# A change to a kernel

A Trainium2 kernel in Tile. Each change is traced through the code before it is run; then its result is given, and at the end why.

## The inputs

From the reference program:

~~~python
D_MODEL = 1024
BATCH = 1
SEQ = 256
DEPTH = 2
HG_HEADS = 4
HG_DK = 128
HG_DV = 128
HG_WIDTH = HG_HEADS * HG_DV
HG_CHUNK = 64
DA_HEADS = 4
DA_HEAD_DIM = 64
DA_V_DIM = 2 * DA_HEAD_DIM
DA_WIDTH = DA_HEADS * DA_V_DIM
Q_BLOCK = 128
D_FF = 2816
N_EXPERTS = 8
TOP_K = 2
D_FF_EXPERT = 3584
N_DENSE = (DEPTH + 1) // 2
N_MOE = DEPTH // 2
ADA_CHUNKS = 6
EPS = 1e-6
IN_SIZES = (HG_HEADS * HG_DK, HG_HEADS * HG_DK, HG_WIDTH, HG_WIDTH,
            DA_HEADS * 2 * DA_HEAD_DIM, DA_HEADS * 2 * DA_HEAD_DIM, DA_WIDTH,
            D_MODEL, D_MODEL)
D_IN = sum(IN_SIZES)
kernel_name = "hybrid_hgrn2_diffattn_moe_adaln"
_drawn_inputs = setup_inputs
def setup_inputs(seed: int = 0) -> dict:
    key = jax.random.key(seed)
    ks = jax.random.split(key, 24)
    f32 = jnp.float32
    D = D_MODEL
    def nrm(k, shape, scale):
        return jax.random.normal(k, shape, f32) * scale
    def gain(k, shape):
        return 1.0 + 0.05 * jax.random.normal(k, shape, f32)
    return {
        "x": nrm(ks[0], (BATCH, SEQ, D), 1.0),
        "c": nrm(ks[1], (BATCH, D), 1.0),
        "ada_w": nrm(ks[2], (DEPTH, D, ADA_CHUNKS * D), 0.5 * D ** -0.5),
        "ada_b": nrm(ks[3], (DEPTH, ADA_CHUNKS * D), 0.02),
        "norm_mix_g": gain(ks[4], (DEPTH, D)),
        "norm_ffn_g": gain(ks[5], (DEPTH, D)),
        "w_in": nrm(ks[6], (DEPTH, D, D_IN), D ** -0.5),
        "hgrn_lb_logits": nrm(ks[7], (DEPTH, HG_HEADS * HG_DK), 0.5),
        "hgrn_norm_g": gain(ks[8], (DEPTH, HG_DV)),
        "da_qnorm_g": gain(ks[9], (DEPTH, DA_HEAD_DIM)),
        "da_knorm_g": gain(ks[10], (DEPTH, DA_HEAD_DIM)),
        "da_lambda": nrm(ks[11], (DEPTH, 4, DA_HEAD_DIM), 0.1),
        "da_subln_g": gain(ks[12], (DEPTH, DA_V_DIM)),
        "w_branch_a": nrm(ks[13], (DEPTH, HG_WIDTH, D), HG_WIDTH ** -0.5),
        "w_branch_b": nrm(ks[14], (DEPTH, DA_WIDTH, D), DA_WIDTH ** -0.5),
        "w_out": nrm(ks[15], (DEPTH, D, D), D ** -0.5),
        "ffn_w1": nrm(ks[16], (N_DENSE, D, D_FF), D ** -0.5),
        "ffn_w3": nrm(ks[17], (N_DENSE, D, D_FF), D ** -0.5),
        "ffn_w2": nrm(ks[18], (N_DENSE, D_FF, D), D_FF ** -0.5),
        "moe_router": nrm(ks[19], (N_MOE, D, N_EXPERTS), D ** -0.5),
        "moe_w1": nrm(ks[20], (N_MOE, N_EXPERTS, D, D_FF_EXPERT), D ** -0.5),
        "moe_w3": nrm(ks[21], (N_MOE, N_EXPERTS, D, D_FF_EXPERT), D ** -0.5),
        "moe_w2": nrm(ks[22], (N_MOE, N_EXPERTS, D_FF_EXPERT, D), D_FF_EXPERT ** -0.5),
    }
def setup_inputs(seed=0):
    import zlib
    import numpy as np
    out = dict(_drawn_inputs(seed))
    spreads = {}
    factors = {'hgrn_norm_g': 4.492,
     'da_qnorm_g': 5.262,
     'da_knorm_g': 4.406,
     'da_lambda': 2.669,
     'da_subln_g': 4.607}
    for name, (base, spread) in spreads.items():
        noise = np.random.default_rng([zlib.crc32(name.encode()), seed]).standard_normal(out[name].shape)
        drawn = base * np.exp(spread * noise) if base else spread * noise
        out[name] = __import__('jax').numpy.asarray(drawn.astype(out[name].dtype))
    for name, factor in factors.items():
        out[name] = (out[name] * factor).astype(out[name].dtype)
    return out
~~~

## The kernel

This version passes the check below. Parts that the changes do not touch are left out, as marked.

~~~python
import math
from contextlib import ExitStack, contextmanager
import concourse.bass as bass
import concourse.tile as tile
from concourse import mybir
from concourse._compat import with_exitstack
F32 = mybir.dt.float32
F32R = mybir.dt.float32r
U8 = mybir.dt.uint8
U32 = mybir.dt.uint32
I32 = mybir.dt.int32
AF = mybir.ActivationFunctionType
ALU = mybir.AluOpType
AX = mybir.AxisListType
P = 128
D = 1024
S = 256
NT = S // P
KD = D // P
DEPTH = 2
HEADS = 4
HD = 64
DFF = 2816
DFE = 3584
NE = 8
EPS = 1e-6
# ... lines 27 to 39 stand in the diff
                 ffn_w2, moe_router, moe_w1, moe_w3, moe_w2, k_ident, k_alibi, k_levels, k_upper, k_iota,
                 out, upto=99):
    nc = tc.nc
    v_, s_, g_, t_ = nc.vector, nc.scalar, nc.gpsimd, nc.tensor
    PSUM = bass.MemoryType.PSUM
    const = ctx.enter_context(tc.tile_pool(name="const", bufs=1))
    keep = ctx.enter_context(tc.tile_pool(name="keep", bufs=2))
    hp = ctx.enter_context(tc.tile_pool(name="hp", bufs=4))
    rawp = ctx.enter_context(tc.tile_pool(name="rawp", bufs=RAW_BUFS))
# ... lines 49 to 56 stand in the diff
        return f"{s}_{uid[0]}"
    def w4(name, dt=F32, tag="r"):
# ... lines 59 to 65 stand in the diff
    phase = [None, None]
    def at():
        return atp.tile([P, 512], F32, tag="at", name=nm("at"))
    def small(shape, name, dt=F32, bufs=None, pool=None):
        return (pool or phase[0]).tile(shape, dt, tag=name, name=nm(name), **({"bufs": bufs} if bufs else {}))
    @contextmanager
    def new_phase(name):
        with tc.tile_pool(name=nm(name), bufs=2) as pool:
            phase[:] = [pool, name]
# ... lines 75 to 82 stand in the diff
        else:
            nc.sync.dma_start(raw, src)
        return raw
    def fill():
        filling[0] += 1
        if fillers and filling[0] % filling[1] == 0:
            fillers.pop(0)()
    def split(r):
        dims = list(r.shape[1:])
        n = 1
        for d in dims:
            n *= d
        wh = splp.tile([P, 1024], F32R, tag="wh", name=nm("wh"))[:, :n]
        wl = splp.tile([P, 1024], F32R, tag="wl", name=nm("wl"))[:, :n]
        if len(dims) == 2:
            wh, wl = (q.rearrange("p (a b) -> p a b", a=dims[0]) for q in (wh, wl))
        s_.activation(wh, r, AF.Copy)
        v_.tensor_tensor(wl, r, wh.bitcast(F32), op=ALU.subtract)
        return wh, wl
    def cols_src(w, k0, c0, nk, ncols):
        return w[k0 * P:(k0 + nk) * P, c0:c0 + ncols].rearrange("(k p) f -> p k f", p=P)
    def three(ps, xh, xl, wh, wl, first, last, x_is_moving):
        for i, (a, b) in enumerate(((xh, wh), (xh, wl), (xl, wh))):
            lhs, rhs = (b, a) if x_is_moving else (a, b)
            t_.matmul(ps, lhsT=lhs, rhs=rhs, start=first and i == 0, stop=last and i == 2)
    xT = [const.tile([P, 4, S], F32, name=f"xT{h}") for h in range(2)]
    ident = const.tile([P, P], F32, name="ident")
    cT = const.tile([P, KD], F32, name="cT")
    nc.sync.dma_start(cT, c.rearrange("o (p k) -> (o p) k", k=KD))
    first_phase = ExitStack()
    first_phase.enter_context(new_phase("mix"))
    x_in = [w4("x_in", tag="g") for _ in range(NT)]
    rows = const.tile([R_ALL, P], F32, name="rows")
    g_.dma_start(ident, k_ident)
    g_.dma_start(rows[R_MIX:R_MIX + 16, :], norm_mix_g.rearrange("l (k p) -> (l k) p", p=P))
    g_.dma_start(rows[R_FFN:R_FFN + 16, :], norm_ffn_g.rearrange("l (k p) -> (l k) p", p=P))
    g_.dma_start(rows[R_LB:R_LB + 8, :], lb_logits.rearrange("l (k p) -> (l k) p", p=P))
    for r0, src in ((R_QN, qnorm_g), (R_KN, knorm_g)):
        for half in range(2):
            g_.dma_start(rows[r0:r0 + 2, half * HD:(half + 1) * HD], src)
    g_.dma_start(rows[R_SUB:R_SUB + 2, :], subln_g)
    g_.dma_start(rows[R_HN:R_HN + 2, :], hgrn_norm_g)
    ones = const.tile([P, P], F32, name="ones")
    v_.memset(ones, 1.0)
    mhalf = const.tile([P, 16], F32, name="mhalf")
    v_.memset(mhalf, -0.5)
    cs = const.tile([P, KD], F32, name="cs")
    s_.activation(cs, cT, AF.Silu)
    csr = const.tile([P, KD, 32], F32, name="csr")
    v_.tensor_copy(csr, cs.unsqueeze(2).broadcast_to((P, KD, 32)))
    def ada_steps(l, r):
        got = {}
        wv = ada_w[l].rearrange("(p k) f -> k p f", k=KD)
        def first():
            got["bias"] = adb = small([P, 512], "adb", pool=keep, bufs=1)
            nc.sync.dma_start(adb, ada_b[l, r * 2048:(r + 1) * 2048].rearrange("(q f) -> q f", q=4).unsqueeze(1)
                              .broadcast_to((4, 32, 512)))
            got["ps"] = adp.tile([P, 512], F32, tag="ada", name=nm("ada"))
        def step(k):
            if k == 0:
                first()
            raw = load(wv[k, :, r * 2048:(r + 1) * 2048])
            if k == 0:
                got["acc"] = raw
            acc, nd = got["acc"], ADA_DVE[l, r]
            if k == 0 and nd:
                v_.tensor_scalar(acc, raw, cs[:, 0:1], None, op0=ALU.mult)
            elif k < nd:
                v_.scalar_tensor_tensor(acc, raw, cs[:, k:k + 1], acc, op0=ALU.mult, op1=ALU.add)
            if k >= nd - 1:
                lhs, rhs, st = (csr[:, k, :], raw, k == 0) if k >= nd else (ones[:, :32], acc, True)
                for q in range(4):
                    t_.matmul(got["ps"][32 * q:32 * q + 32, :], lhsT=lhs, rhs=rhs[:, q * 512:(q + 1) * 512],
                              start=st, stop=k == KD - 1)
            if k == KD - 1:
                row = small([P, 512], "row", pool=keep, bufs=1)
                v_.tensor_tensor(row, got["ps"], got["bias"], op=ALU.add)
                ps = ms()
                for j in range(4):
                    t_.transpose(ps[:, j * P:(j + 1) * P], row[:, j * P:(j + 1) * P], ident)
                col = const.tile([P, 4, 4], F32, name=nm("col"))
# ... lines 164 to 174 stand in the diff
    def rstd(dst, sq, n, width):
        v_.tensor_scalar(dst, sq, 1.0 / n, EPS, op0=ALU.mult, op1=ALU.add)
        g_.tensor_tensor(dst, dst, mhalf[:, :width], op=ALU.pow)
    def new_sum():
        return small([P, S], "sumsq", pool=keep)
    def add_square(acc, k):
        sq = small([P, S], "sqk", pool=keep) if k else acc
        s_.activation(sq, xT[k // 4][:, k % 4, :], AF.Square)
        if k:
            v_.tensor_tensor(acc, acc, sq, op=ALU.add)
    def norm_rows(acc):
        ps = ms()
        for t in range(NT):
            t_.matmul(ps[:, t:t + 1], lhsT=acc[:, t * P:(t + 1) * P], rhs=ones[:, 0:1], start=True, stop=True)
        r = small([P, NT], "r", pool=keep)
        rstd(r, ps[:, :NT], D, NT)
        diag = small([P, NT, P], "diag", pool=keep, bufs=1)
        rb = ms()
        for t in range(NT):
            v_.tensor_scalar(diag[:, t, :], ident, r[:, t:t + 1], None, op0=ALU.mult)
            t_.matmul(rb[:, t * P:(t + 1) * P], lhsT=ones, rhs=diag[:, t, :], start=True, stop=True)
        return rb
    def norm_T(rb, gain, sc, sh):
        gm = small([P, KD], "gm", pool=keep)
        v_.scalar_tensor_tensor(gm, sc, 1.0, gain, op0=ALU.add, op1=ALU.mult)
        hs, ls = [], []
        for h in range(2):
            hi = w4("hh", F32R, "h").rearrange("p (k t) -> p k t", k=4)
            lo = w4("hl", F32R, "h").rearrange("p (k t) -> p k t", k=4)
            hs.append(hi)
            ls.append(lo)
            for i in range(4):
                k = h * 4 + i
                val = small([P, S], "val", pool=keep, bufs=2)
                v_.scalar_tensor_tensor(val, xT[h][:, i, :], gm[:, k:k + 1], rb[:, :S], op0=ALU.mult, op1=ALU.mult)
                s_.activation(hi[:, i, :], val, AF.Identity, bias=sh[:, k:k + 1])
                v_.scalar_tensor_tensor(lo[:, i, :], val, sh[:, k:k + 1], hi[:, i, :].bitcast(F32),
                                        op0=ALU.add, op1=ALU.subtract)
        return hs, ls
    def proj_T(w, c0, xh, xl, nk, evac, ncols):
        cw = 512 if nk == 4 else 256
        for b0 in range(0, ncols, cw):
            ps = {}
            for k0 in range(0, nk, 8):
                kn = min(8, nk - k0)
                raw = load(cols_src(w, k0, c0 + b0, kn, cw), k=kn)[:, :kn * cw].rearrange("p (k f) -> p k f", k=kn)
                fill()
                uw = cw // 2
                for u in range(2):
                    wh, wl = split(raw[:, :, u * uw:(u + 1) * uw])
                    for g in range(uw // P):
                        gg = (u * uw) // P + g
                        if k0 == 0:
                            ps[gg] = mm()
                        for k in range(kn):
                            kk = k0 + k
# ... lines 231 to 234 left out
    def proj_N(w, c0, xh, xl, evac):
        ps = [mm() for _ in range(NT)]
        for k0 in range(0, KD, 4):
            raw = load(cols_src(w, k0, c0, 4, 512), k=4)
            fill()
            for h in range(2):
                wh, wl = split(raw[:, h * 1024:(h + 1) * 1024])
                for t in range(NT):
                    tok = slice(t * P, (t + 1) * P)
                    for k in range(2):
                        kk = k0 + 2 * h + k
                        fs = slice(k * 512, (k + 1) * 512)
# ... lines 247 to 257 left out
    ada = {}
    steps, ada[0, 0] = ada_steps(0, 0)
# ... lines 260 to 283 left out
    v_.tensor_tensor(lmx, lb0, lb1, op=ALU.max)
# ... lines 285 to 302 left out
    def to_branch(nat, gain, tag, psum):
        hi = heads(w4("oh", F32R, tag))
        lo = heads(w4("ol", F32R, tag))
# ... lines 306 to 323 left out
    def mixer(l, hT):
# ... lines 325 to 374 left out
        v_.tensor_tensor(q, q, f, op=ALU.mult)
        tot = f.rearrange("p h t -> p (h t)")
        more = w4("tot")
        used = 0
# ... lines 379 to 390 left out
        ps = ms()
# ... lines 392 to 429 left out
        for bq in range(NT):
            nk = (bq + 1) * P
            po = ms()
            for hp in range(HEADS // 2):
# ... lines 434 to 452 left out
                for i in range(2):
# ... lines 454 to 457 left out
                    pt = at()
                    for t in range(bq + 1):
                        t_.transpose(pt[:, t * P:(t + 1) * P], pr[:, 0, i, t * P:(t + 1) * P], ident)
                    wT = small([P, S], "wT")
                    s_.activation(wT[:, :nk], pt[:, :nk], AF.Copy)
# ... lines 463 to 466 left out
            v_.tensor_tensor(od[:, bq, :].rearrange("p (h f) -> p h f", h=HEADS), po.rearrange("p (h f) -> p h f", h=HEADS),
                             r.unsqueeze(2).broadcast_to((P, HEADS, P)), op=ALU.mult)
        ob = to_branch([od[:, t, :] for t in range(NT)], gain_s[:, l:l + 1], "a", at)
        gates = []
        for c0 in (C_GA, C_GB):
            parts = []
            for i in range(2):
                gt = heads(w4("gt", tag="g"))
                proj_T(W, c0 + i * 512, xh, xl, KD, lambda g, ps, gt=gt: s_.activation(gt[:, g, :], ps, AF.Tanh, scale=0.5), 512)
                parts.append(gt)
            gates.append(parts)
        yh, yl = [], []
        for i in range(2):
            for wb, oo, gt in ((w_branch_a, oa, gates[0]), (w_branch_b, ob, gates[1])):
                def ev_b(g, ps, gt=gt[i]):
                    v_.scalar_tensor_tensor(gt[:, g, :], gt[:, g, :], 1.0, ps, op0=ALU.add, op1=ALU.mult)
                proj_T(wb[l], i * 512, oo[0], oo[1], HEADS, ev_b, 512)
            a, bb = gates[0][i], gates[1][i]
            hi, lo = heads(w4("yh", F32R, "h")), heads(w4("yl", F32R, "h"))
            v_.tensor_tensor(a, a, bb, op=ALU.add)
            s_.activation(hi, a, AF.Copy, scale=0.5)
            v_.scalar_tensor_tensor(lo.rearrange("p h t -> p (h t)"), a.rearrange("p h t -> p (h t)"), 0.5,
                                    hi.rearrange("p h t -> p (h t)").bitcast(F32), op0=ALU.mult, op1=ALU.subtract)
            yh.append(hi)
            yl.append(lo)
        return yh, yl
    def dense_ffn(hT, l):
        xh, xl = hT
        hh, hl = [], []
        for g0 in range(0, DFF // P, 2):
            if g0 % 4 == 0:
                hh.append(w4("uh", F32R).rearrange("p (g t) -> p g t", g=4))
                hl.append(w4("ul", F32R).rearrange("p (g t) -> p g t", g=4))
            sa = small([P, 2, S], "sa")
            hi, lo = (q[-1][:, g0 % 4:g0 % 4 + 2, :] for q in (hh, hl))
            proj_T(ffn_w1[0], g0 * P, xh, xl, KD, lambda g, ps, sa=sa: s_.activation(sa[:, g, :], ps, AF.Silu), 256)
            def ev_u(g, ps, sa=sa, hi=hi, lo=lo):
                v_.tensor_tensor(sa[:, g, :], sa[:, g, :], ps, op=ALU.mult)
                s_.activation(hi[:, g, :], sa[:, g, :], AF.Copy)
                v_.tensor_tensor(lo[:, g, :], sa[:, g, :], hi[:, g, :].bitcast(F32), op=ALU.subtract)
            proj_T(ffn_w3[0], g0 * P, xh, xl, KD, ev_u, 256)
        acc, ev_x = residual_T(lambda: ada[l, 2]["col"][:, 8:16])
        proj_T(ffn_w2[0], 0, hh, hl, DFF // P, ev_x, D)
        return acc
    def natural(t, j, ps):
        for k in range(4):
            t_.transpose(ps[:, k * P:(k + 1) * P], xT[j][:, k, t * P:(t + 1) * P], ident)
# ... lines 514 to 520 stand in the diff
        rg = small([P, KD, NE], "rg", bufs=1)
        v_.tensor_tensor(rg, router, gm.unsqueeze(2).broadcast_to((P, KD, NE)), op=ALU.mult)
        rsh = small([P, KD, NE], "rsh", bufs=1)
        v_.tensor_tensor(rsh, router, sh.unsqueeze(2).broadcast_to((P, KD, NE)), op=ALU.mult)
        rsum = small([P, NE], "rsum", bufs=1)
        v_.tensor_reduce(rsum, rsh.rearrange("p k e -> p e k"), axis=AX.X, op=ALU.add)
        ps = at()
# ... lines 528 to 545 stand in the diff
            for t in range(NT):
                t_.matmul(lp[t][:, :NE], lhsT=xT[g // 4][:, g % 4, t * P:(t + 1) * P], rhs=rg[:, g, :],
                          start=g == 0, stop=g == KD - 1)
            if g == 3:
                turn(0)
        proj_T(w_out[l], 0, y[0], y[1], KD, ev_r, D)
        for t in range(NT):
            t_.matmul(lp[t][:, NE:NE + 1], lhsT=acc[:, t * P:(t + 1) * P], rhs=ones[:, 0:1], start=True, stop=True)
        turn(1)
        r = small([P, NT], "r", pool=keep)
        for t in range(NT):
            v_.tensor_scalar(r[:, t:t + 1], lp[t][:, NE:NE + 1], 1.0 / D, EPS, op0=ALU.mult, op1=ALU.add)
        g_.tensor_tensor(r, r, mhalf[:, :NT], op=ALU.pow)
        lg = small([P, NT, NE], "lg", bufs=1)
        m8 = small([P, NT, NE], "m8", bufs=1)
        i8 = small([P, NT, NE], "i8", U32, bufs=1)
        for t in range(NT):
            v_.scalar_tensor_tensor(lg[:, t, :], lp[t][:, :NE], r[:, t:t + 1], rc, op0=ALU.mult, op1=ALU.add)
# ... lines 564 to 567 left out
        oh = small([P, NT * 2, NE], "oh", bufs=1)
        v_.tensor_tensor(oh, iota[:, :NE].unsqueeze(1).broadcast_to((P, NT * 2, NE)),
                         fi.rearrange("p t i -> p (t i)").unsqueeze(2).broadcast_to((P, NT * 2, NE)), op=ALU.is_equal)
        ohv = oh.rearrange("p (t i) e -> p t i e", i=2)
        mask = small([P, NT, NE], "mask", bufs=1)
        v_.tensor_tensor(mask, ohv[:, :, 0, :], ohv[:, :, 1, :], op=ALU.add)
        ps = at()
        maskv = mask.rearrange("p t e -> p (t e)")
        t_.matmul(ps[:, 0:16], lhsT=upper, rhs=maskv, start=True, stop=False)
        t_.matmul(ps[:, 8:16], lhsT=ones, rhs=mask[:, 0, :], start=False, stop=True)
        t_.matmul(ps[:, 16:32], lhsT=ones, rhs=maskv, start=True, stop=True)
        posm = small([P, NT, NE], "posm", bufs=1)
        v_.scalar_tensor_tensor(posm.rearrange("p t e -> p (t e)"), ps[:, :16], 1.0, maskv, op0=ALU.add, op1=ALU.mult)
        v_.tensor_scalar(posm, posm, -1.0, None, op0=ALU.add)
        cnt = small([P, NE], "cnt", bufs=1)
        v_.tensor_reduce(cnt, ps[:, 16:32].rearrange("p (t e) -> p e t", t=NT), axis=AX.X, op=ALU.add)
# ... lines 584 to 592 stand in the diff
        s_.activation(dl, dl, AF.Exp)
        v_.tensor_scalar(wt[:, :, 0:1], dl, 1.0, None, op0=ALU.add)
        v_.reciprocal(wt[:, :, 0:1], wt[:, :, 0:1])
        v_.tensor_tensor(wt[:, :, 1:2], wt[:, :, 0:1], dl, op=ALU.mult)
# ... lines 597 to 642 stand in the diff
                                          start=k0 + k == 0, stop=k0 + k == KD - 1)
                    sa = small([P, 512], "sa")
                    s_.activation(sa, pab[0], AF.Silu)
                    v_.tensor_tensor(sa, sa, pab[1], op=ALU.mult)
                    ps = ms()
                    for k in range(4):
                        t_.transpose(ps[:, k * P:(k + 1) * P], sa[:, k * P:(k + 1) * P], ident)
                    uT = small([P, 512], "sa")
# ... lines 651 to 657 stand in the diff
                                      start=kk == 0, stop=kk == DFE // P - 1)
# ... lines 659 to 810 stand in the diff
    def late_constants():
        nc.sync.dma_start(upper, k_upper)
        nc.sync.dma_start(iota, k_iota)
        nc.sync.dma_start(router, moe_router[0].rearrange("(k p) e -> p k e", p=P))
    lams = []
    def lambdas():
        lamv = w4("lamv")
        nc.sync.dma_start(lamv[:, :DEPTH * 4 * HD], da_lambda.rearrange("l f d -> (l f d)").partition_broadcast(P))
        lprod = w4("lprod")[:, :2 * DEPTH * HD].rearrange("p (n d) -> p n d", d=HD)
        lv = lamv[:, :DEPTH * 4 * HD].rearrange("p (n b d) -> p n b d", b=2, d=HD)
        v_.tensor_tensor(lprod, lv[:, :, 0, :], lv[:, :, 1, :], op=ALU.mult)
        lsum = const.tile([P, 2 * DEPTH], F32, name="lsum")
        v_.tensor_reduce(lsum, lprod, axis=AX.X, op=ALU.add)
        lexp = const.tile([P, 2 * DEPTH], F32, name="lexp")
        s_.activation(lexp, lsum, AF.Exp)
        for l in range(DEPTH):
            lam = const.tile([P, 1], F32, name=f"lam{l}")
            v_.tensor_tensor(lam, lexp[:, 2 * l:2 * l + 1], lexp[:, 2 * l + 1:2 * l + 2], op=ALU.subtract)
            v_.tensor_scalar(lam, lam, 0.8 - 0.6 * math.exp(-0.3 * l), None, op0=ALU.add)
            lams.append(lam)
    def queue(*rounds):
        for lr in rounds:
            steps, ada[lr] = ada_steps(*lr)
            fillers.extend(steps)
    for l in range(DEPTH):
        if upto <= 2 * l:
            break
        if l == 0:
            fillers.append(lambdas)
        queue(*QUEUES[2 * l])
        filling[1] = RATES[2 * l]
        col = ada[l, 0]["col"]
        with first_phase if l == 0 else new_phase("mix"):
# ... lines 844 to 849 left out
        def end_of_mixer():
            acc, ev_x = residual_T(lambda: ada[l, 1]["col"][:, 0:8])
            proj_T(w_out[l], 0, y[0], y[1], KD, ev_x, D)
            return acc
        if upto <= 2 * l + 1:
            end_of_mixer()
            break
        if l % 2 == 0:
            with new_phase("ffn"):
                acc = end_of_mixer()
                queue(*QUEUES[2 * l + 1])
                if l == 0:
                    fillers.append(late_constants)
                filling[1] = RATES[2 * l + 1]
                gain = pcol[:, R_FFN + 8 * l:R_FFN + 8 * l + 8]
                sc, sh = ada[l, 2]["col"][:, 0:8], ada[l, 1]["col"][:, 8:16]
                acc = dense_ffn(norm_T(norm_rows(acc), gain, sc, sh), l)
# ... lines 867 to 879 stand in the diff
                    s_.activation(xs[t][:, j * 512:(j + 1) * 512], ps, AF.Copy)
            store(xs)
_INS = ["x", "c", "ada_w", "ada_b", "norm_mix_g", "norm_ffn_g", "w_in", "hgrn_lb_logits", "hgrn_norm_g", "da_qnorm_g",
        "da_knorm_g", "da_lambda", "da_subln_g", "w_branch_a", "w_branch_b", "w_out", "ffn_w1", "ffn_w3", "ffn_w2",
        "moe_router", "moe_w1", "moe_w3", "moe_w2"]
_OUTS = [((1, S, D), "float32")]
def _constants():
    import numpy as np
    i = np.arange(P)
    slopes = np.float32(2.0) ** (-8.0 * np.arange(1, HEADS + 1) / HEADS).astype(np.float32)
    dist = (i[:, None] + P - np.arange(S)[None, :]).astype(np.float32)
    alibi = np.where(dist[:, None, :] >= 0, -slopes[None, :, None] * dist[:, None, :], np.float32(-1e30))
    s, t = i[:, None], i[None, :]
    levels = np.stack([((t > s) & ((s ^ t) >= h) & ((s ^ t) < 2 * h)).reshape(P, -1, 2, h)[:, :, 1, :].reshape(P, HD)
                       for h in LEVELS], axis=1)
    return {
# ... lines 896 to 899 left out
        "k_iota": np.broadcast_to(i.astype(np.float32), (P, P)).copy(),
    }
def kernel(**inputs):
# ... lines 903 to 908 left out
    for name, a in given:
        a = _np.ascontiguousarray(a)
        arrays[f"in_{name}_dram"] = a
        args.append(nc.dram_tensor(f"in_{name}_dram", a.shape, mybir.dt.from_np(a.dtype), kind="ExternalInput").ap())
    for i, (shape, dtype) in enumerate(_OUTS):
        args.append(nc.dram_tensor(f"out_{i}_dram", shape, mybir.dt.from_np(_np.dtype(dtype)), kind="ExternalOutput").ap())
# ... lines 915 to 918 left out
~~~

## The check

Each version is built for the chip and then run in the instruction-level simulator with its race detector on. The run must end, and the outputs must be finite and agree with the reference within bounds. A version can fail by a data race, a semaphore race, a deadlock, NaN or inf, wrong values, a read of memory that it has not written, or a refusal by the build. The simulator fills memory that was never written with NaN and refuses most reads of bytes that still belong to an earlier tile. Tile gives a tile its slot at its first write; tiles of one tag take their slots in the order in which the code first writes them, while other ready work may be reordered; a deadlock over slots is found when the kernel is built. The race detector takes semaphore waits and drains, with what follows from them, as order. Queue order serves between TensorE's matmuls and transposes, except in the row-tile case below; on another engine it does not order a compute instruction's write after an earlier compute instruction's read, whatever the distance. It also counts as data races, when nothing orders them, two engines on one PSUM bank and 32-partition quadrant, reads included; two matmuls from different row tiles of one tiling mode into one bank and quadrant; and two Pool instructions in which different Q7 cores both read or both write the same 16 partitions, the cores being counted from each operand's start partition. A wait on an engine's compute instruction covers its earlier compute instructions. Most reads of SBUF or PSUM bytes last written under another tensor's name are refused, padding included.

## Change 1, to the kernel above

~~~diff
--- before.py
+++ after.py
@@ -27,13 +27,12 @@
 LEVELS = (1, 2, 4, 8, 16, 32, 64)
 C_HQ, C_HF, C_HI, C_HG, C_DQ, C_DK, C_DV, C_GA, C_GB = 0, 512, 1024, 1536, 2048, 2560, 3072, 3584, 4608
 R_MIX, R_FFN, R_LB, R_QN, R_KN, R_SUB, R_HN, R_ALL = 0, 16, 32, 40, 42, 44, 46, 48
-RAW_BUFS, SPLIT_BUFS, MM_BUFS, MS_BUFS = 6, 4, 3, 2
-EARLY = (4, 4)
-OV_AT = 1
+RAW_BUFS, RAW_MORE, SPLIT_BUFS, MM_BUFS, MS_BUFS = 6, 4, 4, 2, 2
+OV_AT = 4
 ADA_DVE = {(0, 0): 0, (0, 1): 0, (0, 2): 0, (1, 0): 8, (1, 1): 8, (1, 2): 8}
 QUEUES = (((0, 1), (0, 2)), ((1, 0), (1, 1)), ((1, 2),), ())
 RATES = (2, 2, 2, 1)
-SLOTS = {"mix": {"r": 7, "a": 6, "g": 4}, "ffn": {"r": 12}, "moe": {"x": 4, "r": 4, "a": 6, "g": 4}}
+SLOTS = {"mix": {"r": 7, "a": 6, "g": 4}, "ffn": {"r": 12}, "moe": {"g": 4}}
 @with_exitstack
 def hybrid_trunk(ctx: ExitStack, tc: tile.TileContext, x, c, ada_w, ada_b, norm_mix_g, norm_ffn_g, w_in, lb_logits,
                  hgrn_norm_g, qnorm_g, knorm_g, da_lambda, subln_g, w_branch_a, w_branch_b, w_out, ffn_w1, ffn_w3,
@@ -49,8 +48,9 @@
     splp = ctx.enter_context(tc.tile_pool(name="splp", bufs=SPLIT_BUFS))
     mmp = ctx.enter_context(tc.tile_pool(name="mmp", bufs=MM_BUFS, space=PSUM))
     msp = ctx.enter_context(tc.tile_pool(name="msp", bufs=MS_BUFS, space=PSUM))
-    atp = ctx.enter_context(tc.tile_pool(name="atp", bufs=7 - MM_BUFS - MS_BUFS, space=PSUM))
-    adp = ctx.enter_context(tc.tile_pool(name="adp", bufs=1, space=PSUM))
+    atp = ctx.enter_context(tc.tile_pool(name="atp", bufs=2, space=PSUM))
+    before_experts = ExitStack()
+    adp = before_experts.enter_context(tc.tile_pool(name="adp", bufs=1, space=PSUM))
     uid = [0]
     def nm(s):
         uid[0] += 1
@@ -59,7 +59,11 @@
         if tag == "h":
             return hp.tile([P, 1024], dt, tag="h", name=nm(name))
         return phase[0].tile([P, 1024], dt, tag=tag, name=nm(name), bufs=SLOTS[phase[1]][tag])
+    turn_mm = [0]
     def mm():
+        turn_mm[0] += 1
+        if turn_mm[0] % 3 == 0 and turn_mm[0] > 0:
+            return adp.tile([P, 512], F32, tag="mm3", name=nm("mm"))
         return mmp.tile([P, 512], F32, tag="mm", name=nm("mm"))
     def ms():
         return msp.tile([P, 512], F32, tag="ms", name=nm("ms"))
@@ -75,8 +79,9 @@
             yield
     fillers = []
     filling = [0, 1]
-    def load(src, **dims):
-        raw = rawp.tile([P, 2048], F32, tag="raw", name=nm("raw"))
+    def load(src, raw=None, **dims):
+        if raw is None:
+            raw = rawp.tile([P, 2048], F32, tag="raw", name=nm("raw"))
         if dims:
             n = src.shape[1] * src.shape[2]
             nc.sync.dma_start(raw[:, :n].rearrange("p (k f) -> p k f", **dims), src)
@@ -164,11 +169,10 @@
                 v_.tensor_copy(col, ps.rearrange("p (j q r) -> p q j r", j=4, r=32)[:, :, :, 0])
                 got["row"], got["col"] = row, col.rearrange("p q j -> p (q j)")
         return [lambda k=k: step(k) for k in range(KD)], got
-    def to_bcast(row, q0, name):
-        b = w4(name, tag="a")
+    def to_bcast(row, q0, b):
         for i in range(2):
             q = q0 + i
-            ps = ms()
+            ps = at()
             t_.matmul(ps, lhsT=ones[32 * q:32 * q + 1, :], rhs=row[32 * q:32 * q + 1, :], start=True, stop=True)
             s_.activation(b[:, i * 512:(i + 1) * 512], ps, AF.Copy)
         return b
@@ -514,7 +518,7 @@
     def store(xs):
         for t in range(NT):
             nc.sync.dma_start(out[0, t * P:(t + 1) * P, :], xs[t])
-    def moe(y, l):
+    def moe(y, l, pdp):
         gain, sc, sh = pcol[:, R_FFN + 8 * l:R_FFN + 8 * l + 8], ada[l, 2]["col"][:, 0:8], ada[l, 1]["col"][:, 8:16]
         gm = small([P, KD], "gm", pool=keep)
         v_.scalar_tensor_tensor(gm, sc, 1.0, gain, op0=ALU.add, op1=ALU.mult)
@@ -528,18 +532,21 @@
         t_.matmul(ps[:, :NE], lhsT=ones, rhs=rsum, start=True, stop=True)
         rc = small([P, NE], "rc", bufs=1)
         v_.tensor_copy(rc, ps[:, :NE])
-        g2b = to_bcast(ada[l, 2]["row"], 2, "g2b")
+        grow = small([P, 512], "sa")[:2 * 32, :]
+        nc.sync.dma_start(grow, norm_ffn_g[l].rearrange("(q f) -> q f", q=2).unsqueeze(1).broadcast_to((2, 32, 512)))
+        v_.scalar_tensor_tensor(grow, ada[l, 2]["row"][:2 * 32, :], 1.0, grow, op0=ALU.add, op1=ALU.mult)
+        gmb = to_bcast(grow, 0, w4("gmb", tag="g"))
+        g2b = to_bcast(ada[l, 2]["row"], 2, small([P, D], "g2b", bufs=1))
         lp = [ms() for _ in range(NT)]
-        xs = [w4("xs", tag="a") for _ in range(NT)]
-        xp = [[w4("xp", F32R, "x") for _ in range(NT)] for _ in range(2)]
+        xs = [small([P, D], "xs") for _ in range(NT)]
+        xg = [small([P, D], "xg") for _ in range(NT)]
         def turn(j):
             fs = slice(j * 512, (j + 1) * 512)
             for t in range(NT):
                 ps = mm() if j else at()
                 natural(t, j, ps)
-                s_.activation(xp[0][t][:, fs], ps, AF.Copy)
                 s_.activation(xs[t][:, fs], ps, AF.Copy)
-                v_.tensor_tensor(xp[1][t][:, fs], ps, xp[0][t][:, fs].bitcast(F32), op=ALU.subtract)
+                v_.tensor_tensor(xg[t][:, fs], ps, gmb[:, fs], op=ALU.mult)
         acc, ev_x = residual_T(lambda: ada[l, 1]["col"][:, 0:8])
         def ev_r(g, ps):
             ev_x(g, ps)
@@ -584,9 +591,6 @@
         v_.tensor_reduce(cnt[:, 0:1], cnt, axis=AX.X, op=ALU.max)
         cnti = small([P, 1], "cnti", I32, bufs=1)
         v_.tensor_copy(cnti, cnt[:, 0:1])
-        rw_ = small([P, NT, P], "rows_r", bufs=1)
-        for t in range(NT):
-            v_.tensor_scalar(rw_[:, t, :], ones, r[:, t:t + 1], None, op0=ALU.mult)
         wt = small([P, NT, 2], "wt", bufs=1)
         dl = small([P, NT, 1], "dl", bufs=1)
         v_.tensor_tensor(dl, m8[:, :, 1:2], m8[:, :, 0:1], op=ALU.subtract)
@@ -597,46 +601,45 @@
         v_.tensor_tensor(oh, oh, wt.rearrange("p t i -> p (t i)").unsqueeze(2).broadcast_to((P, NT * 2, NE)), op=ALU.mult)
         comb = small([P, NT, NE], "comb", bufs=1)
         v_.tensor_tensor(comb, ohv[:, :, 0, :], ohv[:, :, 1, :], op=ALU.add)
+        def slots(e, pos, weight):
+            pm = small([P, NT, P], "pm")
+            for t in range(NT):
+                w = weight[:, t:t + 1] if weight is r else weight[:, t, e:e + 1]
+                v_.tensor_scalar(pm[:, t, :], iota, pos[:, t, e:e + 1], w, op0=ALU.is_equal, op1=ALU.mult)
+            return pm
+        def pick(ps, j, pm):
+            for k in range(4):
+                kk = j * 4 + k
+                for t in range(NT):
+                    t_.matmul(ps[:, k * P:(k + 1) * P], lhsT=xg[t][:, kk * P:(kk + 1) * P], rhs=pm[:, t, :],
+                              start=t == 0, stop=t == NT - 1)
+        def way_back(e, pos):
+            pm = slots(e, pos, comb)
+            ps = ms()
+            for t in range(NT):
+                t_.transpose(ps[:, t * P:(t + 1) * P], pm[:, t, :], ident)
+            pt = small([P, NT, P], "pt")
+            s_.activation(pt.rearrange("p t s -> p (t s)"), ps[:, :S], AF.Copy)
+            return pt
         def overflow():
             pos2 = small([P, NT, NE], "pos2", bufs=1)
             v_.tensor_scalar(pos2, posm, -128.0, None, op0=ALU.add)
             for e in range(NE):
-                pm = small([P, NT, P], "ovp", bufs=1)
-                for t in range(NT):
-                    v_.tensor_scalar(pm[:, t, :], iota, pos2[:, t, e:e + 1], None, op0=ALU.is_equal)
-                xo = w4("xo", tag="a")
-                ps = at()
-                for t in range(NT):
-                    t_.matmul(ps[:, :P], lhsT=rw_[:, t, :], rhs=pm[:, t, :], start=t == 0, stop=t == NT - 1)
-                rs = small([P, P], "ovr", bufs=1)
-                v_.tensor_copy(rs, ps[:, :P])
+                xo = small([P, D], "ya")
+                pm = slots(e, pos2, r)
                 for j in range(2):
                     ps = ms()
+                    pick(ps, j, pm)
                     for k in range(4):
-                        ks = slice((j * 4 + k) * P, (j * 4 + k + 1) * P)
-                        for i, (t, part) in enumerate((t, part) for t in range(NT) for part in xp):
-                            t_.matmul(ps[:, k * P:(k + 1) * P], lhsT=part[t][:, ks].bitcast(F32), rhs=pm[:, t, :],
-                                      start=i == 0, stop=i == 3)
                         kk = j * 4 + k
-                        v_.scalar_tensor_tensor(xo[:, ks], ps[:, k * P:(k + 1) * P], gm[:, kk:kk + 1], rs,
-                                                op0=ALU.mult, op1=ALU.mult)
-                        s_.activation(xo[:, ks], xo[:, ks], AF.Identity, bias=sh[:, kk:kk + 1])
-                pt = small([P, NT, P], "ovt", bufs=1)
-                ps = ms()
-                for t in range(NT):
-                    t_.transpose(ps[:, t * P:(t + 1) * P], pm[:, t, :], ident)
-                v_.tensor_copy(pt.rearrange("p t s -> p (t s)"), ps[:, :S])
-                ps = ms()
-                for t in range(NT):
-                    t_.matmul(ps[:, 0:1], lhsT=pm[:, t, :], rhs=comb[:, t, e:e + 1], start=t == 0, stop=t == NT - 1)
-                ws = small([P, 1], "ovw", bufs=1)
-                v_.tensor_copy(ws, ps[:, 0:1])
+                        s_.activation(xo[:, kk * P:(kk + 1) * P], ps[:, k * P:(k + 1) * P], AF.Identity, bias=sh[:, kk:kk + 1])
+                pt = way_back(e, pos2)
                 pd = [at() for _ in range(2)]
                 for ch in range(DFE // 512):
                     pab = [mm() for _ in range(2)]
                     for wm, pa in zip((moe_w1, moe_w3), pab):
                         for k0 in range(0, KD, 2):
-                            rw = w4("orw", tag="a")
+                            rw = small([P, D], "ya")
                             nc.sync.dma_start(rw.rearrange("p (k f) -> p k f", k=2), cols_src(wm[0, e], k0, ch * 512, 2, 512))
                             for k in range(2):
                                 t_.matmul(pa, lhsT=xo[:, (k0 + k) * P:(k0 + k + 1) * P], rhs=rw[:, k * 512:(k + 1) * 512],
@@ -651,7 +654,7 @@
                     s_.activation(uT, ps, AF.Copy)
                     for k in range(4):
                         kk = ch * 4 + k
-                        rw = w4("orw", tag="a")
+                        rw = small([P, D], "ya")
                         nc.sync.dma_start(rw, moe_w2[0, e, kk * P:(kk + 1) * P, :])
                         for h in range(2):
                             t_.matmul(pd[h], lhsT=uT[:, k * P:(k + 1) * P], rhs=rw[:, h * 512:(h + 1) * 512],
@@ -659,152 +662,107 @@
                 for h in range(2):
                     fs = slice(h * 512, (h + 1) * 512)
                     sa = small([P, 512], "sa")
-                    v_.scalar_tensor_tensor(sa, pd[h], ws, g2b[:, fs], op0=ALU.mult, op1=ALU.mult)
+                    v_.tensor_tensor(sa, pd[h], g2b[:, fs], op=ALU.mult)
                     for t in range(NT):
                         ps = ms()
                         t_.matmul(ps, lhsT=pt[:, t, :], rhs=sa, start=True, stop=True)
                         v_.tensor_tensor(xs[t][:, fs], xs[t][:, fs], ps, op=ALU.add)
+        units = [(e, ch) for e in range(NE) for ch in range(DFE // 512)]
         plan = []
-        for e in range(NE):
-            for ch in range(DFE // 512):
-                for wm in (moe_w1, moe_w3):
-                    for k0 in (0, 4):
-                        plan.append((cols_src(wm[0, e], k0, ch * 512, 4, 512), 4))
-            for k0 in range(0, DFE // P, 2):
-                plan.append((moe_w2[0, e, k0 * P:(k0 + 2) * P, :].rearrange("(k p) f -> p k f", p=P), 2))
+        def down_src(e, ch, k0):
+            return moe_w2[0, e, (ch * 4 + k0) * P:(ch * 4 + k0 + 2) * P, :].rearrange("(k p) f -> p k f", p=P), 2
+        for n, (e, ch) in enumerate(units):
+            plan += [(cols_src(wm[0, e], k0, ch * 512, 4, 512), 4) for wm in (moe_w1, moe_w3) for k0 in (0, 4)]
+            if n:
+                plan += [down_src(*units[n - 1], k0) for k0 in (0, 2)]
+        plan += [down_src(*units[-1], k0) for k0 in (0, 2)]
         loaded = []
         def ahead(n):
             while len(loaded) < min(n, len(plan)):
                 src, k = plan[len(loaded)]
-                if EARLY[0] <= len(loaded) < EARLY[1]:
-                    halves = [w4("raw0") for _ in range(2)]
+                more = len(loaded) % (RAW_BUFS + RAW_MORE) >= RAW_BUFS
+                loaded.append(load(src, small([P, 2048], "raw2", bufs=RAW_MORE) if more else None, k=k))
+        used = [0]
+        def next_halves():
+            ahead(used[0] + 1)
+            used[0] += 1
+            return [split(loaded[used[0] - 1][:, h * 1024:(h + 1) * 1024]) for h in range(2)]
+        ahead(RAW_BUFS + RAW_MORE)
+        def gather(e):
+            pm = slots(e, posm, r)
+            hi, lo = (w4("g", F32R, "g") for _ in range(2))
+            for j in range(2):
+                ps = at()
+                pick(ps, j, pm)
+                for k in range(4):
+                    kk = j * 4 + k
+                    ks, src = slice(kk * P, (kk + 1) * P), ps[:, k * P:(k + 1) * P]
+                    s_.activation(hi[:, ks], src, AF.Identity, bias=sh[:, kk:kk + 1])
+                    v_.scalar_tensor_tensor(lo[:, ks], src, sh[:, kk:kk + 1], hi[:, ks].bitcast(F32),
+                                            op0=ALU.add, op1=ALU.subtract)
+            return hi, lo
+        def up(gh, gl):
+            pab = []
+            for _ in range(2):
+                pa = mm()
+                for k0 in (0, 4):
+                    for h, (wh, wl) in enumerate(next_halves()):
+                        for k in range(2):
+                            kk = k0 + 2 * h + k
+                            ks, fs = slice(kk * P, (kk + 1) * P), slice(k * 512, (k + 1) * 512)
+                            three(pa, gh[:, ks], gl[:, ks], wh[:, fs], wl[:, fs], kk == 0, kk == KD - 1, False)
+                pab.append(pa)
+            sa = small([P, 512], "sa")
+            s_.activation(sa, pab[0], AF.Silu)
+            v_.tensor_tensor(sa, sa, pab[1], op=ALU.mult)
+            ps = ms()
+            for k in range(4):
+                t_.transpose(ps[:, k * P:(k + 1) * P], sa[:, k * P:(k + 1) * P], ident)
+            u = w4("u", F32R, "h")
+            s_.activation(u[:, :512], ps, AF.Copy)
+            v_.tensor_tensor(u[:, 512:], ps, u[:, :512].bitcast(F32), op=ALU.subtract)
+            return u
+        def down(ch, u, pd):
+            for k0 in (0, 2):
+                for k, (wh, wl) in enumerate(next_halves()):
+                    us, ul = (slice(o + (k0 + k) * P, o + (k0 + k + 1) * P) for o in (0, 512))
                     for h in range(2):
-                        nc.sync.dma_start(halves[h].rearrange("p (k f) -> p k f", k=k // 2), src[:, h * (k // 2):(h + 1) * (k // 2), :])
-                else:
-                    raw = load(src, k=k)
-                    halves = [raw[:, h * 1024:(h + 1) * 1024] for h in range(2)]
-                loaded.append(halves)
-        used = [0]
-        def next_raw():
-            ahead(used[0] + 1)
-            r = loaded[used[0]]
-            used[0] += 1
-            return r
-        ahead(EARLY[1] - EARLY[0] + RAW_BUFS)
-        def gather(pair):
-            pm = small([P, NT, 2, P], "pm", F32R, bufs=1)
-            for t in range(NT):
-                for j in range(2):
-                    e = 2 * pair + j
-                    v_.tensor_scalar(pm[:, t, j, :], iota, posm[:, t, e:e + 1], None, op0=ALU.is_equal)
-            pmv = [pm[:, t].rearrange("p j s -> p (j s)") for t in range(NT)]
-            ps = at()
-            for t in range(NT):
-                t_.matmul(ps[:, :2 * P], lhsT=rw_[:, t, :], rhs=pmv[t].bitcast(F32), start=t == 0, stop=t == NT - 1)
-            rs = small([P, 2 * P], "rs", bufs=1)
-            v_.tensor_copy(rs, ps[:, :2 * P])
-            gh, gl = [], []
-            for q in range(2):
-                hi = w4("gh", F32R, "g").rearrange("p (k s) -> p k s", k=4)
-                lo = w4("gl", F32R, "g").rearrange("p (k s) -> p k s", k=4)
-                for kk in range(2):
-                    ps = mm() if not pair and (kk or q) else at()
-                    for i in range(2):
-                        k = q * 4 + kk * 2 + i
-                        for n, (t, part) in enumerate((t, part) for t in range(NT) for part in xp):
-                            t_.matmul(ps[:, i * S:(i + 1) * S], lhsT=part[t][:, k * P:(k + 1) * P], rhs=pmv[t],
-                                      start=n == 0, stop=n == 3)
-                    for i in range(2):
-                        k, k4 = q * 4 + kk * 2 + i, kk * 2 + i
-                        val = small([P, S], "val", pool=keep, bufs=2)
-                        v_.scalar_tensor_tensor(val, ps[:, i * S:(i + 1) * S], gm[:, k:k + 1], rs, op0=ALU.mult, op1=ALU.mult)
-                        s_.activation(hi[:, k4, :], val, AF.Identity, bias=sh[:, k:k + 1])
-                        v_.scalar_tensor_tensor(lo[:, k4, :], val, sh[:, k:k + 1], hi[:, k4, :].bitcast(F32),
-                                                op0=ALU.add, op1=ALU.subtract)
-                gh.append(hi)
-                gl.append(lo)
-            return pm, gh, gl
-        def way_back(pair, pm):
-            ps = at()
-            for j in range(2):
+                        fs = slice(h * 512, (h + 1) * 512)
+                        three(pd[h], u[:, us], u[:, ul], wh[:, fs], wl[:, fs],
+                              ch == 0 and k0 + k == 0, ch == DFE // 512 - 1 and k0 + k == 3, False)
+        def scatter(pt, pd, last):
+            ya = small([P, D], "ya")
+            for h in range(2):
+                fs = slice(h * 512, (h + 1) * 512)
+                v_.tensor_tensor(ya[:, fs], pd[h], g2b[:, fs], op=ALU.mult)
                 for t in range(NT):
-                    t_.transpose(ps[:, (j * 2 + t) * P:(j * 2 + t + 1) * P], pm[:, t, j, :].bitcast(F32), ident)
-            pt = small([P, 2, NT, P], "pt", F32R, bufs=1)
-            s_.activation(pt.rearrange("p j t s -> p (j t s)"), ps, AF.Copy)
-            ws = small([P, 2], "ws")
-            ps = at()
-            for j in range(2):
-                for t in range(NT):
-                    t_.matmul(ps[:, j:j + 1], lhsT=pm[:, t, j, :].bitcast(F32), rhs=comb[:, t, 2 * pair + j:2 * pair + j + 1],
-                              start=t == 0, stop=t == NT - 1)
-            v_.tensor_copy(ws, ps[:, :2])
-            return pt, ws
-        def check_overflow():
-            flag = nc.values_load(cnti[0:1, 0:1], min_val=0, max_val=S)
-            with tc.If(flag > P):
-                overflow()
-        gathered = gather(0)
-        for pair in range(NE // 2):
-            pm, gh, gl = gathered
-            for j in range(2):
-                if 2 * pair + j == OV_AT:
-                    check_overflow()
-                slot = slice(j * P, (j + 1) * P)
-                uh, ul = [], []
-                for ch in range(DFE // 512):
-                    pab = []
-                    for wm in range(2):
-                        pa = mm()
-                        for k0 in (0, 4):
-                            raw = next_raw()
-                            for h in range(2):
-                                wh, wl = split(raw[h])
-                                for k in range(2):
-                                    kk = k0 + 2 * h + k
-                                    fs = slice(k * 512, (k + 1) * 512)
-                                    three(pa, gh[kk // 4][:, kk % 4, slot], gl[kk // 4][:, kk % 4, slot], wh[:, fs], wl[:, fs],
-                                          kk == 0, kk == KD - 1, False)
-                        pab.append(pa)
-                    sa = small([P, 512], "sa")
-                    s_.activation(sa, pab[0], AF.Silu)
-                    v_.tensor_tensor(sa, sa, pab[1], op=ALU.mult)
                     ps = ms()
-                    for k in range(4):
-                        t_.transpose(ps[:, k * P:(k + 1) * P], sa[:, k * P:(k + 1) * P], ident)
-                    if ch % 2 == 0:
-                        tag = "h" if ch < 4 else "r"
-                        uh.append(w4("uh", F32R, tag))
-                        ul.append(w4("ul", F32R, tag))
-                    fs = slice((ch % 2) * 512, (ch % 2 + 1) * 512)
-                    s_.activation(uh[ch // 2][:, fs], ps, AF.Copy)
-                    v_.tensor_tensor(ul[ch // 2][:, fs], ps, uh[ch // 2][:, fs].bitcast(F32), op=ALU.subtract)
-                if j == 0:
-                    pt, ws = way_back(pair, pm)
-                if j and pair + 1 < NE // 2:
-                    gathered = gather(pair + 1)
-                pd = [mm() for _ in range(2)]
-                for k0 in range(0, DFE // P, 2):
-                    raw = next_raw()
-                    for k in range(2):
-                        wh, wl = split(raw[k])
-                        kk = k0 + k
-                        us = slice((kk % 8) * P, (kk % 8 + 1) * P)
-                        for h in range(2):
-                            fs = slice(h * 512, (h + 1) * 512)
-                            three(pd[h], uh[kk // 8][:, us], ul[kk // 8][:, us], wh[:, fs], wl[:, fs],
-                                  kk == 0, kk == DFE // P - 1, False)
-                ya, yh, yl = w4("ya", tag="a"), w4("yh", F32R, "a"), w4("yl", F32R, "a")
-                for h in range(2):
-                    fs = slice(h * 512, (h + 1) * 512)
-                    v_.scalar_tensor_tensor(ya[:, fs], pd[h], ws[:, j:j + 1], g2b[:, fs], op0=ALU.mult, op1=ALU.mult)
-                    s_.activation(yh[:, fs], ya[:, fs], AF.Copy)
-                    v_.tensor_tensor(yl[:, fs], ya[:, fs], yh[:, fs].bitcast(F32), op=ALU.subtract)
-                    for t in range(NT):
-                        ps = ms()
-                        t_.matmul(ps, lhsT=pt[:, j, t, :], rhs=yh[:, fs], start=True, stop=False)
-                        t_.matmul(ps, lhsT=pt[:, j, t, :], rhs=yl[:, fs], start=False, stop=True)
-                        v_.tensor_tensor(xs[t][:, fs], xs[t][:, fs], ps, op=ALU.add)
-        store(xs)
+                    t_.matmul(ps, lhsT=pt[:, t, :], rhs=ya[:, fs], start=True, stop=True)
+                    v_.tensor_tensor(xs[t][:, fs], xs[t][:, fs], ps, op=ALU.add)
+                    if last:
+                        nc.sync.dma_start(out[0, t * P:(t + 1) * P, fs], xs[t][:, fs])
+        def finish(e, ch, u, pd):
+            down(ch, u, pd)
+            if ch == DFE // 512 - 1:
+                scatter(way[0], pd, e == NE - 1)
+        parts, before, way = gather(0), None, [None]
+        for n, (e, ch) in enumerate(units):
+            if ch == 0:
+                here = parts
+                pd = [pdp.tile([P, 512], F32, tag="pd", name=nm("pd")) for _ in range(2)]
+            u = up(*here)
+            if before:
+                finish(*before)
+            before = (e, ch, u, pd)
+            if n == OV_AT:
+                flag = nc.values_load(cnti[0:1, 0:1], min_val=0, max_val=S)
+                with tc.If(flag > P):
+                    overflow()
+            if ch == 2:
+                way[0] = way_back(e, posm)
+            if ch == 4 and e + 1 < NE:
+                parts = gather(e + 1)
+        finish(*before)
     upper = const.tile([P, P], F32, name="upper")
     iota = const.tile([P, P], F32, name="iota")
     router = const.tile([P, KD, NE], F32, name="router")
@@ -867,13 +825,15 @@
                 while fillers:
                     fillers.pop(0)()
         else:
-            with new_phase("moe"):
-                moe(y, l)
+            before_experts.close()
+            turn_mm[0] = -(1 << 30)
+            with tc.tile_pool(name="pdp", bufs=2, space=PSUM) as pdp, new_phase("moe"):
+                moe(y, l, pdp)
     if upto < 4:
         with new_phase("moe"):
             xs = []
             for t in range(NT):
-                xs.append(w4("xs", tag="a"))
+                xs.append(small([P, D], "xs"))
                 for j in range(2):
                     ps = at()
                     natural(t, j, ps)
~~~

### Trace

1. The hunks, in order.
- Constants: `MM_BUFS` 3 to 2, `RAW_MORE` 4, `OV_AT` 4, `SLOTS["moe"]` reduced to `{"g": 4}`.
- Pools: `atp` fixed at 2; `adp` moves into `before_experts`.
- `mm()`: every third call takes `adp.tile(..., tag="mm3")`.
- `load` accepts a given tile; `to_bcast` takes its destination and uses `at()`.
- `moe`: new `grow`, `gmb` (tag "g"), `g2b`, `xs`, `xg`; `xp` and `rw_` removed.
- New `slots`, `pick`, `way_back`; `overflow` takes `xo` and `rw` from tag "ya".
- Expert loop rewritten per (e, ch) with `pd` from `pdp`, tag "raw2", `u` on tag "h".
- Caller: closes `adp`, disables "mm3", opens `pdp` with 2 bufs.

2. PSUM banks. The Trainium skill, "PSUM — Partial Sum Buffer", gives 8 banks of 2 KiB per partition, and each `[P, 512]` F32 tile is one bank. Before the experts: mm 2, ms 2, at 2, `adp` with "ada" 1 and "mm3" 1, total 8. In `moe`: 2 + 2 + 2 + `pdp` 2 = 8. The old sum was 3 + 2 + 2 + 1 = 8, which agrees with `7 - MM_BUFS - MS_BUFS`. It fits.

3. Pool order. `adp` is opened last among the outer pools and closed after the "mix" phase of layer 1. Can a filler still ask `adp` for a tile after the close? `QUEUES[2]` queues round (1, 2), and `proj_T(w_out...)` inside `moe` calls `fill()`. The lines that end the mixer phase (844 to 849) are left out. `moe` reads `ada[l, 2]["col"]` on its first line, so all steps have been traced by then.

4. "mm3" rotation. `proj_T` holds up to 4 `mm()` tiles per block when `nk == 4`, but `kn` covers all of k, so each is finished in turn. With `nk = 22`, `cw = 256`, two tiles live across `k0` = 0, 8, 16. Two consecutive calls are (mm, mm), (mm, mm3) or (mm3, mm); each pair has its slots. `proj_N` also holds two. After `turn_mm[0] = -(1 << 30)` the test `> 0` fails and only `mmp` serves.

5. `mm` with 2 slots in `moe`. `up` takes `pa` twice, both released by `s_.activation(sa, pab[0], AF.Silu)` and the following multiply. `pd` no longer comes from `mm()`. `overflow` holds `pab` (2 mm) and `pd` (2 at), with `ps` from `ms()`. At `n == OV_AT` both `pab` of `up` have been read, and `lp` is long released, so those slots are free.

6. `grow` on tag "sa": the DMA writes partitions 0 to 63, the vector op reads `row[:64]` and `grow`, both starting at partition 0. `to_bcast` reads partitions 0 and 32 into separate `at()` banks. All read bytes were written under that name.

7. Tag "g", 4 slots: `gmb` takes one until `turn(1)`; `gather(0)` takes two; `gather(1)` at ch 4 takes the last free slot and the one `gmb` released. `gather(2)` at (1, 4) needs the tiles of e = 0, last read in `up` at (0, 6). No cycle.

8. Tag "pd", 2 slots. At (1, 0) new tiles are named, but their first write is in `finish(1, 0)`, after `finish(0, 6)` and `scatter` have read the old pair. `way[0]` at that scatter still holds the `pt` of e = 0, since the next `way_back` comes at (1, 2). The slots pass in order.

9. Raw tiles. `plan` order is up(0), up(1), down(0), up(2), down(1), which matches the consumption `up(n)`, `finish(n-1)`. Count: 56 × 4 + 56 × 2 = 336. Loads 0 to 5 use "raw", 6 to 9 "raw2", 10 waits on load 0, consumed first. `overflow` uses neither tag.

10. Tag "ya". `small([P, D], "ya")` passes no `bufs`, and `new_phase` opens `tc.tile_pool(name=nm(name), bufs=2)`, so the tag has 2 slots. In `overflow`, e = 0:
- `xo = small([P, D], "ya")` is written by the Identity activations: slot A.
- ch 0, w1, k0 = 0: `rw = small([P, D], "ya")` gets slot B; matmuls read `xo` and `rw`; B is released.
- k0 = 2: the next `rw` needs a slot. A is held by `xo`, B is free again after its two matmuls. Does the allocator demand A? Slots come from the tag's free pool, and a tile is given one at its first write, so B serves.
- This continues through 7 × (8 + 4) = 84 `rw` tiles on one slot. `xo` is last read at ch 6, w3.
- e = 1: `xo` takes whichever slot is free.
No outer "ya" tile is alive at n = 4, the first `scatter` being at n = 7. The matmuls that release B need only `xo`, which is complete, so the cycle does not form.

11. Other tags inside the `If`. "pm": `gather(0)` and `way_back(0)` tiles are dead by n = 4, leaving 2 free. "pt": the tile from `way_back(0, posm)` at n = 2 lives until n = 7 and holds one slot; `overflow` needs one at a time, released by the scatter matmuls of the same e. "sa": `sa` then `uT` make 2 live at most; the outer `sa` was read by its transposes before the block. `u` of n = 4 and the open `pd` group live across the block on tags it does not touch.

12. PSUM readers. In `turn`, `s_.activation(xs..., ps)` and `v_.tensor_tensor(xg..., ps, gmb)` both read one bank with no data dependency. Reads by two engines count as a race, but the tile tracker serialises same-bank pairs of two engines within a tensor, which closes it. The same covers `gather`, where ScalarE reads slice k+1 while VectorE reads slice k.

13. Accumulation flags. `pick` opens four groups in a bank one after another, each finished at `t == 1` before the next `start`; earlier data stay and are not added to again. `down` starts at ch 0, k 0 and stops at ch 6, k 3.

14. Values. Gathered: x · gm · r + sh, with `gmb` = (1 + sc) · gain along features; row q of round 2 holds columns q·512, so rows 0, 1 are sc and 2, 3 the gate, matching `col[:, 0:8]`. `comb` rides in `pt`; unrouted tokens have position −1 and match nothing. Matmuls in `pick` and `scatter` have F32 on both sides. Each DVE op has one PSUM input.

15. SBUF, KiB per partition, moe phase. Old: 18 × 4 = 72, pm 2, pt 2, rs 1, rows_r 1, ov tiles 2.5, sa 4: about 84.5. New: g 16, g2b 4, xs 8, xg 8, ya 8, raw2 32, sa 4, pm 2, pt 2: 84. No growth.

16. Stores: in the last `scatter` each `xs[t][:, fs]` is stored after its final add, four pieces covering `out`.

17. Weighing. No certain fault was found. The riskiest new accesses are the single spare "ya" slot in `overflow`, closed because `xo` is complete before any `rw` is consumed, and the double PSUM read in `turn`, closed by bank tracking on `ps`. The mid-trace close of `adp` beneath no open pool is the remaining build risk. The forecast is a pass.

Verdict before the run: it passes the check (chance of passing: 66 in 100).

### Result

The version deadlocked.

~~~text
DeadlockException: Deadlock detected!
Tile raw_2433_11932 (needed by I-11933, InstDMACopy from kernel.py::87) is waiting for a slot of tag 'raw' of pool 'rawp' (bufs=6); all of that tag's slots are held by raw_2372_11685, raw_2377_11707, raw_2385_11740, raw_2390_11762, raw_2396_11785, raw_2401_11807.
Tile pt_1289_7828 (needed by I-7789, BassTileConditionalBlock from kernel.py::759) is waiting for a slot of tag 'pt' of pool 'moe_1033' (bufs=2); only 1 of that tag's slots is held (by pt_1211_7483), but this control-flow block can't start until as many are free as its body uses.
Tile wh_2373_11687 (needed by I-11689, InstActivation from kernel.py::104) is waiting for a slot of tag 'wh' of pool 'splp' (bufs=4); all of that tag's slots are held by wh_2362_11642, wh_2364_11646, wh_2367_11664, wh_2369_11668.
Tile raw2_2473_12092 (needed by I-12093, InstDMACopy from kernel.py::87) is waiting for a slot of tag 'raw2' of pool 'moe_1033' (bufs=4); all of that tag's slots are held by raw2_2407_11830, raw2_2412_11852, raw2_2420_11885, raw2_2425_11907.
If the tiles on a line above must be live at the same time, raise bufs= for their tag or give some of them another tag.
  line 875, in kernel: with tile.TileContext(nc, schedule_with_timeline_sim=True) as tc:
~~~

## Trying a fix

The message's `pt` line decides: a conditional block needs pt_1289_7828, only one of two slots is held, by pt_1211_7483, and the block starts only with as many free as its body uses. In `overflow`, `way_back(e, pos2)` takes a `pt` per expert, eight over two slots. The held tile is `way_back(0, posm)`, called at n = 2; its last reader is `scatter` at n = 7. That scatter updates `xs`, which the block at `OV_AT` = 4 also updates, so it waits for the block. Step 11 counted one slot as enough. The raw, raw2 and wh waits are work behind the block. No outer `pt` may live across it. Calling `way_back` after n = 4 supplies that, keeping `OV_AT` and the pool sizes; extra bufs might only raise the body's demand.

~~~diff
--- before.py
+++ after.py
@@ -759,5 +759,5 @@
                 with tc.If(flag > P):
                     overflow()
-            if ch == 2:
+            if ch == 5:
                 way[0] = way_back(e, posm)
             if ch == 4 and e + 1 < NE:
~~~

At n = 4 no outer `pt` exists, so both slots are free for the block. The tile made at ch 5 precedes its scatter at the next expert's ch 0, and the next comes at that expert's ch 5. Outer `pm`, `sa`, `ms`, `mm` and `at` tiles at n = 4 have readers ahead of the block, and `ya` has none. `way_back` now follows `gather(e + 1)`, with two `pm` slots for both. No space is added. Races or values hidden by the failed build remain the risk. Chance of passing: 77 in 100.

The patched version passed the check.

The pass confirms that `way_back` at `ch == 5` ends the deadlock; the patched version was not run on a chip. The patch removes the wait that closed the cycle, and each outer `pt` is now made three chunks later. "No outer `pt` may live across it" is too wide: it holds while the body shares the two-slot tag. A separate tag for the body's `pt` is another place to mend.

## Why change 1 failed

The message gives the deciding rule: a control-flow block starts only when as many slots of a tag are free as its body uses. How that count is formed is not printed; with one of two slots free, the block still waited. Before the change the outer tile could live across the check because `overflow` had its own tag, "ovt" with `bufs=1`, and drew nothing from "pt".

On a chip. The build stops while the instructions are being ordered, so no program exists and nothing reaches a chip.

The trace in hindsight. Step 11 went wrong. It found the holder, "lives until n = 7 and holds one slot", and closed with "`overflow` needs one at a time, released by the scatter matmuls of the same e". That is how straight-line code rotates through a tag. It was assumed without checking that a `tc.If` body is given slots tile by tile, whereas the block is scheduled as a unit and waits for its slots at entry.

The diff held the warning: it removes `pt = small([P, NT, P], "ovt", bufs=1)` and routes the body through the shared `way_back`. Step 17 then left "pt" out of its ranking. The three risks it named, the spare "ya" slot, the double PSUM read in `turn` and the mid-trace close of `adp`, stand unchanged in the patched version. The counts of steps 2, 9, 10 and 15 (8 banks, 336 loads, 84 `rw` tiles, 84.5 and 84 KiB) recount correctly. In step 10, "need only `xo`" fits the tiles of `moe_w1` and `moe_w3`; the matmuls on those of `moe_w2` read `uT` instead, which is made from earlier tiles, so its conclusion is not changed.

To carry over. When a `tc.If` body and the code around it draw tiles from one tag, through a shared helper or directly, list each tag that the body allocates and check whether an outer tile of that tag is written before the block and last read after it. The block waits at entry for all the slots its body uses, so one free slot of two was not enough here. Such an outer tile does not hold the block up where as many slots as the body uses stay free beside it.
